# A change to a kernel

A Trainium2 kernel in Tile. Each change is traced through the code before it is run; then its result is given, and at the end why.

## The inputs

From the reference program:

~~~python
D_MODEL = 2048
BATCH = 1
SEQ = 512
DEPTH = 1
HEAD_DIM = 64
RWKV_WIDTH = 3 * D_MODEL // 8
POOL_WIDTH = D_MODEL // 4
SB_WIDTH = D_MODEL - RWKV_WIDTH - POOL_WIDTH
D_MIX = RWKV_WIDTH + POOL_WIDTH + SB_WIDTH
RWKV_HEADS = RWKV_WIDTH // HEAD_DIM
SB_HEADS = SB_WIDTH // HEAD_DIM
DECAY_RANK = 64
ICLR_RANK = 64
POOL_WINDOWS = (2, 4, 8, 16)
POOL_GROUPS = len(POOL_WINDOWS)
POOL_GROUP_WIDTH = POOL_WIDTH // POOL_GROUPS
SB_BLOCK = 128
RMS_EPS = 1e-6
GN_EPS = 64e-5
A_COLS = 4 * RWKV_WIDTH + DECAY_RANK + ICLR_RANK
B_COLS = 2 * POOL_WIDTH
C_COLS = 4 * SB_WIDTH
IN_COLS = A_COLS + B_COLS + C_COLS
kernel_name = "hymba_rwkv7_pool_stickbreak"
_first_inputs = setup_inputs
_narrow_inputs = setup_inputs
~~~

The reference program's inputs, by name, type and shape:

~~~text
x: float32 [1, 512, 2048]
norm_g: float32 [1, 2048]
w_in: float32 [1, 2048, 7296]
mu_a: float32 [1, 3200]
w_up: float32 [1, 64, 768]
w0: float32 [1, 768]
a_up: float32 [1, 64, 768]
a0: float32 [1, 768]
k_k: float32 [1, 768]
k_a: float32 [1, 768]
r_k: float32 [1, 12, 64]
gn_g: float32 [1, 768]
gn_b: float32 [1, 768]
pool_w: float32 [1, 4, 128, 128]
pool_scale: float32 [1, 512]
qn_g: float32 [1, 64]
kn_g: float32 [1, 64]
w_out: float32 [1, 2048, 2048]
~~~

## The kernel

This version passes the check below.

~~~python
import math
from contextlib import ExitStack
import concourse.bass as bass
import concourse.tile as tile
from concourse import mybir
from concourse._compat import with_exitstack
F32 = mybir.dt.float32
F32R = mybir.dt.float32r
AF = mybir.ActivationFunctionType
ALU = mybir.AluOpType
P = 128
D = 2048
T = 512
HD = 64
C = 64
NC_ = T // C
KT = D // P
NPAIR = 6
NPOOL = 4
WINDOWS = (2, 4, 8, 16)
RMS_EPS = 1e-6
GN_EPS = 64e-5
V_G = 0
V_MU = 16
V_W0 = 41
V_A0 = 47
V_KK = 53
V_KA = 59
V_RK = 65
V_GNG = 71
V_GNB = 77
V_PS = 83
V_QN = 87
V_KN = 88
NV = 89
K_ID = 0
K_ONE = 128
K_STRICT = 256
K_INCL = 320
K_ICNT = 384
K_UNIT = 448
NK = 449
NFIRST = 3
BANKS = {"pj": 2, "g": 3, "c": 2, "y": 1}
MARGIN = 1.5
TIGHT = 0.05
AHEAD = 300
EVACUATE = 25
DL = 4.0
def tile_order():
    tiles = [("wdad", 0)]
    for p in range(NPAIR):
        tiles += [("k", p), ("r", p), ("v", p), ("ga", p)]
        tiles += [("cq", p), ("ck", p), ("cv", p), ("cg", p)]
    for g in range(NPOOL):
        tiles += [("pu", g), ("pg", g)]
    return tiles
def tile_column(kind, i):
    rw, dec, pool = 768, 64, 512
    a_cols = 4 * rw + 2 * dec
    base = {
        "r": 0, "k": rw, "v": 2 * rw, "ga": 3 * rw, "wdad": 4 * rw,
        "pu": a_cols, "pg": a_cols + pool,
        "cq": a_cols + 2 * pool, "ck": a_cols + 2 * pool + rw,
        "cv": a_cols + 2 * pool + 2 * rw, "cg": a_cols + 2 * pool + 3 * rw,
    }[kind]
    return base + i * P
TILES = tile_order()
TILE_INDEX = {t: n for n, t in enumerate(TILES)}
MU_TILES = [t for t in TILES if t[0] in ("wdad", "k", "r", "v", "ga")]
MU_INDEX = {t: n for n, t in enumerate(MU_TILES)}
Y_TILE = {("a", i): i for i in range(6)} | {("b", i): 6 + i for i in range(4)} | {("c", i): 10 + i for i in range(6)}
class Pace:
    def __init__(self):
        self.now = 0.0
        self.ready = {}
        self.read = {}
        self.busy = {"dve": [], "act": [], "pool": []}
        self.slots = {}
        self.queue = 0.0
    @staticmethod
    def key(a):
        return a.tensor.name if hasattr(a, "tensor") else a.name
    @staticmethod
    def free(a):
        n = 1
        for e in a.shape[1:]:
            n *= e
        return n
    def place(self, eng, at, cost):
        q = self.busy[eng]
        i, t = 0, at
        for i, (b, e) in enumerate(q):
            if e <= t:
                continue
            if t + cost <= b:
                q.insert(i, (t, t + cost))
                break
            t = e
        else:
            q.append((t, t + cost))
        del q[:-80]
        return t + cost
    def cost(self, eng, f, out, ins):
        n = self.free(out)
        if eng == "act":
            return 0.2 + n * 0.00083
        if eng == "pool":
            if f in ("memset", "affine_select"):
                return 0.2 + n * 0.0015
            return 0.1 + n * 0.0031
        if f == "tensor_tensor_scan":
            n *= 2
        if f in ("tensor_scalar", "memset"):
            n *= 0.5
        return 0.165 + n * 0.00104
    read_psum = frozenset()
    def record(self, eng, f, out, ins):
        at = self.now
        for a in ins:
            at = max(at, self.ready.get(self.key(a), 0.0))
        end = self.place(eng, at, self.cost(eng, f, out, ins))
        self.ready[self.key(out)] = end + 0.12
        for a in ins:
            k = self.key(a)
            self.read[k] = max(self.read.get(k, 0.0), end)
    def matmul(self, out, lhsT, rhs):
        n = self.free(rhs)
        m = self.free(lhsT)
        if rhs.dtype == F32R:
            c = max(n / 2400.0 + 0.010, 0.19 * m / 128)
        else:
            c = max(4 * max(n, 64) / 2400.0, 0.214 if m > 64 else 0.1) * (0.6 if m <= 64 or rhs.shape[0] <= 64 else 1.0)
        self.now += c + 0.004
        self.ready[self.key(out)] = self.now + 0.28
    def transfer(self, out, src):
        at = max(self.now, self.ready.get(self.key(src), 0.0))
        if at < self.now + 1.0:
            at = self.queue = max(at, self.queue) + 0.45
        self.ready[self.key(out)] = at + DL
    def bank(self, tag, bufs, nm):
        q = self.slots.setdefault(tag, [])
        if len(q) >= bufs:
            q.remove(min(q, key=lambda k: self.read.get(k, 1e9)))
        q.append(nm)
    def bank_at(self, tag, bufs):
        q = self.slots.get(tag, [])
        if len(q) < bufs:
            return 0.0
        return min(self.read.get(k, 1e9) for k in q)
class Timed:
    def __init__(self, engine, eng, pace):
        self.engine, self.eng, self.pace = engine, eng, pace
    def __getattr__(self, f):
        call = getattr(self.engine, f)
        if f == "preload_act_table_set":
            return call
        def issue(*args, **kw):
            aps = [a for a in list(args) + list(kw.values()) if hasattr(a, "shape")]
            out = kw["out"] if "out" in kw else args[0]
            ins = [a for a in aps if a is not out]
            if f != "memset":
                self.pace.record(self.eng, f, out, ins)
            return call(*args, **kw)
        return issue
@with_exitstack
def hybrid_trunk_kernel(ctx: ExitStack, tc: tile.TileContext, x, xT, w_in, w_out, vecs, consts, up_w, pool_w, out, tap=None):
    nc = tc.nc
    pace = Pace()
    pe = nc.tensor
    dve, act, pool = Timed(nc.vector, "dve", pace), Timed(nc.scalar, "act", pace), Timed(nc.gpsimd, "pool", pace)
    def dma(out, in_, queue=nc.sync):
        pace.transfer(out, in_)
        queue.dma_start(out=out, in_=in_)
    cp = ctx.enter_context(tc.tile_pool(name="cp", bufs=1))
    hp = ctx.enter_context(tc.tile_pool(name="hp", bufs=1))
    wp = ctx.enter_context(tc.tile_pool(name="wp", bufs=2))
    yp = ctx.enter_context(tc.tile_pool(name="yp", bufs=1))
    rp = ctx.enter_context(tc.tile_pool(name="rp", bufs=1))
    ap = ctx.enter_context(tc.tile_pool(name="ap", bufs=1))
    tp = ctx.enter_context(tc.tile_pool(name="tp", bufs=13))
    dr = ctx.enter_context(tc.tile_pool(name="dr", bufs=2, space=bass.MemoryType.DRAM))
    ps = ctx.enter_context(tc.tile_pool(name="ps", bufs=1, space=bass.MemoryType.PSUM))
    uid = [0]
    def name(s):
        uid[0] += 1
        return f"{s}_{uid[0]}"
    TW = T + 16
    def tmpr(s="tr"):
        return tp.tile([P, TW], F32R, tag="t", name=name(s))[:, 0:T]
    def tmp(s="t", cols=T):
        return tp.tile([P, TW], F32, tag="t", name=name(s))[:, 0:cols]
    def bank(tag, s):
        t = ps.tile([P, 512], F32, tag=tag, bufs=BANKS[tag], name=name(s))
        pace.bank(tag, BANKS[tag], Pace.key(t))
        return t
    def pj():
        return bank("pj", "pj")
    def gb(s="g"):
        return bank("g", s)
    def cb(s="c"):
        return bank("c", s)
    vec = cp.tile([P, NV], F32, name="vec")
    dma(out=vec, in_=vecs)
    kon = cp.tile([P, NK], F32, name="kon")
    ident = kon[:, K_ID:K_ID + P]
    bone = kon[:, K_ONE:K_ONE + P]
    strict = kon[:, K_STRICT:K_STRICT + C]
    incl = kon[:, K_INCL:K_INCL + C]
    unit = kon[:, K_UNIT:K_UNIT + 1]
    ones_c = cp.tile([P, P], F32, name="ones_c")
    dve.memset(ones_c, 1.0)
    bone_r = cp.tile([P, P], F32R, name="bone_r")
    bmean_r = cp.tile([P, P], F32R, name="bmean_r")
    biases = cp.tile([P, 4], F32, name="biases")
    for i, b in enumerate((RMS_EPS, GN_EPS, -0.5, 0.0)):
        dve.memset(biases[:, i:i + 1], b)
    eps_rms, eps_gn, neg_half = biases[:, 0:1], biases[:, 1:2], biases[:, 2:3]
    nvec = cp.tile([P, 14], F32, name="nvec")
    def load_constants():
        dma(out=kon, in_=consts)
        dve.tensor_copy(out=bone_r, in_=bone)
        dve.tensor_scalar(bmean_r, bone, 1.0 / HD, None, ALU.mult)
        dve.tensor_scalar(nvec[:, 0:12], vec[:, V_W0:V_W0 + 12], -1.0, None, ALU.mult)
        dve.tensor_scalar(nvec[:, 12:13], vec[:, V_QN:V_QN + 1], HD ** -0.5, None, ALU.mult)
    amr_flat = rp.tile([P, NC_ * 4 * C], F32, tag="amr", name="amr")
    amr = amr_flat.rearrange("p (c a t) -> p c a t", c=NC_, a=4)
    lt = rp.tile([P, NC_, 2, C], F32, tag="lt", name="lt")
    hh = [hp.tile([P, T], F32R, tag=f"hh{k}", name=f"hh{k}") for k in range(KT)]
    hl = [hp.tile([P, T], F32R, tag=f"hl{k}", name=f"hl{k}") for k in range(KT)]
    rstd = cp.tile([P, T], F32, name="rstd")
    xsum = cp.tile([P, 2, 4], F32, name="xsum")
    warm = ps.tile([P, 512], F32, tag="pj", bufs=BANKS["pj"], name="warm")
    for _ in range(11):
        pe.matmul(warm[:, 0:P], ones_c, ones_c, start=True, stop=True)
    xk = []
    raw0 = {}
    KQ = 4
    for pl, tag, parts in ((ap, "q2", 1), (ap, "k2", 1), (ap, "w30", 1), (rp, "bk", 2), (rp, "bkt", 2), (rp, "rx", 2),
                           (rp, "uv", 2), (None, "amr", 3), (ap, "w20", 1), (ap, "w21", 1)):
        if pl is None:
            xt = amr_flat[:, 0:parts * T].rearrange("p (k t) -> p k t", k=parts)
        else:
            xt = pl.tile([P, parts, T], F32, tag=tag, name=name("x"))
        k = len(xk)
        dma(out=xt, in_=xT[k:k + parts].rearrange("k p t -> p k t"))
        xk += [xt[:, i, :] for i in range(parts)]
        for n in range(NFIRST if len(xk) > 2 else 1):
            j = n if len(xk) > 2 else len(xk) - 1
            kq = 0 if len(xk) < 4 else (len(xk) - 1) // KQ
            if (kq, j) not in raw0:
                raw0[kq, j] = tmp("fr")
                dma(out=raw0[kq, j], in_=w_in[j, :, kq * KQ * P:(kq + 1) * KQ * P])
    def load_h(k):
        g = vec[:, V_G + k:V_G + k + 1]
        act.activation(hh[k], xk[k], AF.Copy, scale=g)
        dve.scalar_tensor_tensor(hl[k], xk[k], g, hh[k].bitcast(F32), ALU.mult, ALU.subtract)
    def row_sums():
        for i in range(8):
            xs = yp.tile([P, D // 2], F32, tag="y12" if i % 2 == 0 else "y14", name=name("xs"))
            dma(out=xs, in_=x[(i // 2) * P:(i // 2 + 1) * P, (i % 2) * (D // 2):(i % 2 + 1) * (D // 2)])
            act.activation(xs, xs, AF.Square, accum_out=xsum[:, i % 2, i // 2:i // 2 + 1])
    def newton_rsqrt(ms, eps, bias, t=None):
        y0 = tmp("y0")
        act.activation(y0, ms, AF.Ln, bias=bias)
        act.activation(y0, y0, AF.Exp, scale=-0.5)
        t = tmp("nt") if t is None else t
        dve.tensor_tensor(t, y0, y0, ALU.mult)
        dve.scalar_tensor_tensor(t, ms, eps, t, ALU.add, ALU.mult)
        dve.tensor_scalar(t, t, -0.5, 1.5, ALU.mult, ALU.add)
        return y0, t
    def emit_rstd():
        rt = cp.tile([P, 3, 4], F32, name="rt")
        ms, y0, t = rt[:, 0, :], rt[:, 1, :], rt[:, 2, :]
        dve.tensor_tensor(ms, xsum[:, 0, :], xsum[:, 1, :], ALU.add)
        dve.tensor_scalar(ms, ms, 1.0 / D, RMS_EPS, ALU.mult, ALU.add)
        act.activation(y0, ms, AF.Ln)
        act.activation(y0, y0, AF.Exp, scale=-0.5)
        dve.tensor_tensor(t, y0, y0, ALU.mult)
        dve.tensor_tensor(t, ms, t, ALU.mult)
        dve.tensor_scalar(t, t, -0.5, 1.5, ALU.mult, ALU.add)
        dve.tensor_tensor(y0, y0, t, ALU.mult)
        dg = tmp("dg")
        for i in range(4):
            dve.tensor_scalar(dg[:, i * P:(i + 1) * P], ident, y0[:, i:i + 1], None, ALU.mult)
        rb = gb("rb")
        pe.matmul(rb, ones_c, dg, start=True, stop=True)
        dve.tensor_copy(out=rstd, in_=rb)
    tasks = []
    def mm(o, lhsT, rhs, start=True, stop=True):
        pe.matmul(o, lhsT, rhs, start=start, stop=stop)
        pace.matmul(o, lhsT, rhs)
    def transpose(o, src):
        pe.transpose(o, src, ident)
        pace.now += 0.11
        pace.ready[Pace.key(o)] = pace.now + 0.28
    def need(*tiles, tag=None, margin=MARGIN):
        def at():
            t = max([pace.ready.get(Pace.key(a), 0.0) for a in tiles] + [0.0])
            return margin + (max(t, pace.bank_at(tag, BANKS[tag])) if tag else t)
        return at
    def soon(*tiles):
        return need(*tiles, margin=-1.5)
    def spawn(gen):
        tasks.append([gen, lambda: 0.0])
    def pump(force=False):
        for t in list(tasks):
            while t in tasks and (force or t[1]() <= pace.now):
                try:
                    t[1] = next(t[0])
                except StopIteration:
                    tasks.remove(t)
                    break
                if t[1] is None:
                    t[1] = lambda: 0.0
                    break
    got = {}
    def split(src):
        h = tmpr("sh")[:, 0:src.shape[-1]]
        l = tmpr("sl")[:, 0:src.shape[-1]]
        act.copy(out=h, in_=src)
        dve.tensor_tensor(l, src, h.bitcast(F32), ALU.subtract)
        return h, l
    def block_sum(o, blocks, parts):
        mm(o, blocks, parts[0], True, False)
        mm(o, blocks, parts[1], False, True)
    HK = KT // 2
    def split_weights(src):
        raw = wp.tile([P, HK * P], F32, tag="raw", bufs=2, name=name("raw"))
        dma(out=raw, in_=src)
        wh = wp.tile([P, HK * P], F32R, tag="wh", name=name("wh"))
        wl = wp.tile([P, HK * P], F32R, tag="wl", name=name("wl"))
        act.copy(out=wh, in_=raw)
        dve.tensor_tensor(wl, raw, wh.bitcast(F32), ALU.subtract)
        return wh, wl
    def three(out_ps, ah, al, bh, bl, first, last):
        mm(out_ps, ah, bh, first, False)
        pump()
        mm(out_ps, ah, bl, False, False)
        pump()
        mm(out_ps, al, bh, False, last)
        pump()
    stream = []
    for n in range(NFIRST, len(TILES)):
        for half in range(2):
            stream.append(w_in[n, :, half * HK * P:(half + 1) * HK * P])
    first_out = len(stream)
    for n in range(4):
        for kk in range(KT // 2):
            stream.append(w_out[n, kk])
    fetched = {}
    def fetch(i):
        if i < len(stream) and i not in fetched:
            with tc.high_priority(offset=AHEAD if i > 1 else 60):
                fetched[i] = split_weights(stream[i])
    def weights(i):
        fetch(i)
        fetch(i + 1)
        return fetched.pop(i)
    def project(n):
        o = pj()
        for half in range(2):
            wh, wl = weights(2 * (n - NFIRST) + half)
            for j in range(HK):
                k = half * HK + j
                sl = slice(j * P, (j + 1) * P)
                three(o, wh[:, sl], wl[:, sl], hh[k], hl[k], k == 0, k == KT - 1)
        return o
    def scaled(o):
        u = tmp("u")
        with tc.high_priority(offset=EVACUATE):
            dve.tensor_tensor(u, o, rstd, ALU.mult)
        return u
    def shifted(o, n, dst=None):
        mu = vec[:, V_MU + MU_INDEX[TILES[n]]:V_MU + MU_INDEX[TILES[n]] + 1]
        u = tmp("u", T + 1)
        pool.memset(u[:, 0:1], 0.0)
        with tc.high_priority(offset=EVACUATE):
            dve.tensor_tensor(u[:, 1:], o, rstd, ALU.mult)
        d = tmp("d")
        pool.tensor_tensor(d, u[:, :T], u[:, 1:], ALU.subtract)
        s = dst if dst is not None else d
        dve.scalar_tensor_tensor(s, d, mu, u[:, 1:], ALU.mult, ALU.add)
        return s
    def sigmoid(src, bias=None, post=None):
        e = tmp("e")
        if bias is None:
            act.activation(e, src, AF.Exp, scale=-1.0)
        else:
            act.activation(e, src, AF.Exp, scale=-1.0, bias=bias)
        pool.tensor_scalar(e, e, 1e18, None, ALU.min)
        act.activation(e, e, AF.Ln, bias=1.0)
        if post is None:
            act.activation(e, e, AF.Exp, scale=-1.0)
        else:
            act.activation(e, e, AF.Exp, scale=-1.0, bias=post)
        return e
    yt = {}
    ypair = {}
    def ytile(branch, i):
        n = Y_TILE[(branch, i)]
        if n >= 12:
            if n - n % 2 not in ypair:
                ypair[n - n % 2] = yp.tile([P, 2 * T], F32, tag=f"y{n - n % 2}", name=f"y{n - n % 2}")
            yt[n] = ypair[n - n % 2][:, n % 2 * T:(n % 2 + 1) * T]
            return yt[n]
        yt[n] = yp.tile([P, T], F32, tag=f"y{n}", name=f"y{n}")
        return yt[n]
    def scratch(slot, s):
        return yp.tile([P, T], F32, tag=f"y{6 + slot}", name=name(s))
    def silu_into(dst, src):
        s = sigmoid(src)
        pool.tensor_tensor(dst, src, s, ALU.mult)
    wd2 = cp.tile([P, T], F32R, name="wd2")
    ad2 = cp.tile([P, T], F32R, name="ad2")
    lo, hi = slice(0, HD), slice(HD, P)
    quad = ((0, lo, hi), (1, hi, lo))
    B = 32
    def rwkv(p):
        col = lambda v: vec[:, v + p:v + p + 1]
        while ("k", p) not in got or (p > 0 and not done.get(("mid", p - 1))):
            yield None
        ks = got.pop(("k", p))
        up = tmp("up", 2 * P)
        dma(out=up, in_=up_w[p])
        uph, upl = split(up)
        sq = tmp("sq")
        act.activation(sq, ks, AF.Square, scale=col(V_KK))
        sqp = split(sq)
        yield need(uph, upl, wd2, tag="g")
        dec = gb("dec")
        mm(dec, uph[:, 0:P], wd2, True, False)
        mm(dec, upl[:, 0:P], wd2, False, True)
        lam = sigmoid(dec, bias=nvec[:, p:p + 1], post=neg_half)
        yield need(ad2, tag="g")
        av = gb("av")
        mm(av, uph[:, P:2 * P], ad2, True, False)
        mm(av, upl[:, P:2 * P], ad2, False, True)
        a = sigmoid(av, bias=nvec[:, 6 + p:7 + p])
        yield need(*sqp, tag="g")
        ss = gb("ss")
        block_sum(ss, bone_r, sqp)
        rn = sq
        dve.tensor_scalar(rn, ss, 1e-24, None, ALU.max)
        act.activation(rn, rn, AF.Ln)
        act.activation(rn, rn, AF.Exp, scale=-0.5)
        c = tmp("c")
        for j in range(NC_):
            cj = slice(j * C, (j + 1) * C)
            dve.tensor_tensor_scan(c[:, cj], unit.to_broadcast([P, C]), lam[:, cj], 0.0, ALU.mult, ALU.add)
        e = tmp("E", NC_ * (C + 1)).rearrange("p (c t) -> p c t", c=NC_)
        pool.memset(e[:, :, 0:1], 1.0)
        c3 = c.rearrange("p (c t) -> p c t", t=C)
        act.activation(e[:, :, 1:], c3, AF.Exp, scale=-1.0)
        ei = lam
        act.activation(ei, c, AF.Exp)
        ei3 = ei.rearrange("p (c t) -> p c t", t=C)
        ec = rp.tile([P, NC_], F32, tag="ec", name=name("ec"))
        pool.tensor_copy(out=ec, in_=e[:, :, C])
        yield soon(rn)
        kkn = rn
        dve.scalar_tensor_tensor(kkn, ks, col(V_KK), rn, ALU.mult, ALU.mult)
        kk3 = kkn.rearrange("p (c t) -> p c t", t=C)
        ba = c
        dve.tensor_tensor(ba, kkn, a, ALU.mult)
        ba3 = ba.rearrange("p (c t) -> p c t", t=C)
        kp = a
        dve.tensor_scalar(a, a, 1.0, col(V_KA), ALU.subtract, ALU.mult)
        dve.scalar_tensor_tensor(kp, a, 1.0, ks, ALU.add, ALU.mult)
        kp3 = kp.rearrange("p (c t) -> p c t", t=C)
        while p > 0 and not done.get(("rwkv", p - 1)):
            yield None
        bk = rp.tile([P, NC_, 2, C], F32, tag="bk", name=name("bk"))
        for h, s, other in quad:
            pool.memset(amr[other, :, h, :], 0.0)
            dve.scalar_tensor_tensor(bk[s, :, h, :], ba3[s], -1.0, ei3[s], ALU.mult, ALU.mult)
            dve.tensor_tensor(bk[s, :, 1 - h, :], kp3[s], ei3[s], ALU.mult)
            dve.tensor_tensor(amr[s, :, h, :], kk3[s], e[s, :, 0:C], ALU.mult)
        while ("r", p) not in got:
            yield None
        rs = got.pop(("r", p))
        r3 = rs.rearrange("p (c t) -> p c t", t=C)
        dve.tensor_tensor(amr[lo, :, 2, :], r3[lo], e[lo, :, 1:], ALU.mult)
        pool.tensor_tensor(amr[hi, :, 3, :], r3[hi], e[hi, :, 1:], ALU.mult)
        m1 = tmp("m1")
        dve.scalar_tensor_tensor(m1, rs, col(V_RK), kp, ALU.mult, ALU.mult)
        yield soon(rs)
        bkt = rp.tile([P, NC_, P], F32, tag="bkt", name=name("bkt"))
        rx = rp.tile([P, NC_, 2, C], F32, tag="rx", name=name("rx"))
        ms = strict.rearrange("p (o t) -> p o t", o=1)
        mi = incl.rearrange("p (o t) -> p o t", o=1)
        for half in range(2):
            cs = slice(4 * half, 4 * half + 4)
            for h, s, other in quad:
                yield need(*([amr_flat, bk] if half == 0 and h == 0 else []), tag="g")
                g = gb("gm")
                for j in range(4):
                    cc = 4 * half + j
                    mm(g[:, j * P:(j + 1) * P], bk[:, cc, :, :], amr[:, cc, h:4:2, :])
                g4 = g.rearrange("p (c a t) -> p c a t", c=4, a=2)
                dve.tensor_tensor(lt[s, cs, h, :], g4[s, :, 0, :], ms[s].to_broadcast([HD, 4, C]), ALU.mult)
                dve.tensor_tensor(amr[other, cs, h, :], g4[other, :, 0, :], ms[other].to_broadcast([HD, 4, C]), ALU.mult)
                dve.tensor_tensor(rx[:, cs, h, :], g4[:, :, 1, :], mi.to_broadcast([P, 4, C]), ALU.mult)
        s1 = dr.tile([32, B, B], F32, tag="s1", name=name("s1"))
        s2 = dr.tile([32, B, B], F32, tag="s2", name=name("s2"))
        s1v = s1.rearrange("(c h b) s t -> s c h b t", h=2, b=2)
        s2v = s2.rearrange("(c h b) s t -> s c h b t", h=2, b=2)
        for h in range(2):
            for b in range(2):
                r0 = h * HD + b * B
                dma(out=s1v[:, :, h, b, :], in_=lt[r0:r0 + B, :, h, b * B:(b + 1) * B])
        for half in range(2):
            yield need(bk, tag="g")
            tr = gb("tr")
            for j in range(4):
                transpose(tr[:, j * P:(j + 1) * P], bk[:, 4 * half + j, :, :])
            act.copy(out=bkt[:, 4 * half:4 * half + 4, :], in_=tr.rearrange("p (c t) -> p c t", c=4))
        nblk = rp.tile([P, B, B], F32, tag="bk", name=name("nblk"))
        xblk = tmp("xblk", 8 * B).rearrange("p (i t) -> p i t", t=B)
        s1r = s1.rearrange("k (i g) t -> g k i t", g=4)
        s2r = s2.rearrange("k (i g) t -> g k i t", g=4)
        for r in range(4):
            dma(out=nblk[r * B:(r + 1) * B], in_=s1)
        dma(out=xblk, in_=s1r)
        yield soon(xblk)
        pr = tmp("pr")
        for j in range(1, B - 1):
            m = B - 1 - j
            ni = (j + 3) // 4
            prv = pr[:, :ni * m].rearrange("p (s t) -> p s t", t=m)
            dve.tensor_tensor(prv, xblk[:, 0:ni, j:j + 1].to_broadcast([P, ni, m]),
                              nblk[:, j:j + 1, j + 1:B].to_broadcast([P, ni, m]), ALU.mult)
            dve.tensor_tensor(xblk[:, 0:ni, j + 1:B], xblk[:, 0:ni, j + 1:B], prv, ALU.add)
            if j % 6 == 0:
                yield soon(xblk)
        for r in range(4):
            dve.memset(xblk.rearrange("p i t -> p (i t)")[r * B:(r + 1) * B, r:8 * B:B + 4], 1.0)
        dma(out=s2r, in_=xblk)
        for h in range(2):
            for b in range(2):
                r0 = h * HD + b * B
                dma(out=lt[r0:r0 + B, :, h, b * B:(b + 1) * B], in_=s2v[:, :, h, b, :])
        while ("v", p) not in got:
            yield None
        vs = got.pop(("v", p))
        m1p = split(m1)
        yield need(*m1p, tag="g")
        bn = gb("bn")
        block_sum(bn, bone_r, m1p)
        bv = scratch(0, "bv")
        dve.tensor_tensor(bv, bn, vs, ALU.mult)
        uv = rp.tile([P, NC_, 2, C], F32, tag="uv", name=name("uv"))
        yield need(vs, tag="g")
        vt = gb("vt")
        for j in range(4):
            transpose(vt[:, j * P:(j + 1) * P], vs[:, j * P:(j + 1) * P])
        vt4 = vt.rearrange("p (c h v) -> p c h v", c=4, h=2)
        for h, dst in ((0, hi), (1, lo)):
            for par, src in ((0, lo), (1, hi)):
                dve.tensor_copy(out=uv[dst, par::2, h, :], in_=vt4[src, :, h, :])
        yield soon(lt)
        xt = tmp("xt", NC_ * B)
        xt3 = xt.rearrange("p (c t) -> p c t", t=B)
        for h in range(2):
            dve.transpose(xt3[h * HD:h * HD + B], lt[h * HD:h * HD + B, :, h, 0:B])
        yield need(xt, tag="g")
        q1 = gb("q1")
        w1 = tmp("w1", NC_ * B)
        for cc in range(NC_):
            for h in range(2):
                r0 = h * HD
                mm(q1[r0 + B:r0 + 2 * B, cc * B:(cc + 1) * B], lt[r0:r0 + B, cc, h, B:C], xt3[r0:r0 + B, cc, :])
        for h in range(2):
            r0 = h * HD + B
            dve.tensor_copy(out=w1[r0:r0 + B, :], in_=q1[r0:r0 + B, :NC_ * B])
        yield need(w1, tag="g")
        q2 = gb("q2")
        for cc in range(NC_):
            for h in range(2):
                r0 = h * HD
                mm(q2[r0:r0 + B, cc * B:(cc + 1) * B], w1[r0 + B:r0 + C, cc * B:(cc + 1) * B], lt[r0 + B:r0 + C, cc, h, B:C])
        for h in range(2):
            r0 = h * HD
            dve.tensor_copy(out=lt[r0:r0 + B, :, h, B:C], in_=q2[r0:r0 + B, :NC_ * B].rearrange("p (c t) -> p c t", t=B))
        done[("mid", p)] = True
        y = scratch(1, "yc")
        for h, s, o in quad:
            pool.memset(uv[s, 0, h, :], 0.0)
        for cc in range(NC_):
            last = cc + 1 == NC_
            yield need(amr_flat, uv, tag="c", margin=TIGHT)
            wus = cb("wus")
            wps, ups, sps = wus[:, 0:P], wus[:, P:P + C], wus[:, 2 * P:3 * P]
            mm(wps, amr[:, cc, 0:2, :], uv[:, cc, :, :])
            wsb = rp.tile([P, C], F32, tag="wsb", bufs=2, name=name("wsb"))
            dve.tensor_copy(out=wsb[lo, :], in_=wps[lo, 0:C])
            dve.tensor_copy(out=wsb[hi, :], in_=wps[hi, C:P])
            if not last:
                se = rp.tile([P, C], F32, tag="se", bufs=2, name=name("se"))
                for h, s, o in quad:
                    pool.tensor_scalar(se[s, :], uv[s, cc, h, :], ec[s, cc:cc + 1], None, ALU.mult)
            yield need(wsb, lt, tag="y" if cc % 4 == 0 else None, margin=TIGHT)
            mm(ups, lt[:, cc, :, :], wsb)
            if cc % 4 == 0:
                ybank = bank("y", "y")
            yps = ybank[:, (cc % 4) * P:(cc % 4 + 1) * P]
            mm(yps, uv[:, cc, :, :], amr[:, cc, 2:4, :], True, False)
            dve.tensor_copy(out=uv[lo, cc, 0, :], in_=ups[lo, :])
            dve.tensor_copy(out=uv[hi, cc, 1, :], in_=ups[hi, :])
            yield need(uv, margin=TIGHT + 0.1)
            if not last:
                mm(sps, bkt[:, cc, :], uv[:, cc, :, :])
                for h, s, o in quad:
                    dve.scalar_tensor_tensor(uv[s, cc + 1, h, :], sps[s, h * C:(h + 1) * C], ec[s, cc:cc + 1], se[s, :], ALU.mult, ALU.add)
            mm(yps, uv[:, cc, :, :], rx[:, cc, :, :], False, True)
            if cc % 4 == 3:
                y4 = ybank.rearrange("p (c h t) -> p c h t", c=4, h=2)
                yo = y[:, (cc - 3) * C:(cc + 1) * C].rearrange("p (c t) -> p c t", t=C)
                for h, s, o in quad:
                    act.copy(out=yo[s], in_=y4[s, :, h, :])
        done[("rwkv", p)] = True
        yp2 = split(y)
        yield need(*yp2, tag="g")
        mu = gb("mu")
        block_sum(mu, bmean_r, yp2)
        dve.tensor_tensor(y, y, mu, ALU.subtract)
        sq = tmp("sq")
        act.activation(sq, y, AF.Square)
        sqp = split(sq)
        yield need(*sqp, tag="g")
        var = gb("var")
        block_sum(var, bmean_r, sqp)
        act.activation(sq, var, AF.Ln, bias=eps_gn)
        act.activation(sq, sq, AF.Exp, scale=-0.5)
        dve.scalar_tensor_tensor(y, y, col(V_GNG), sq, ALU.mult, ALU.mult)
        dve.scalar_tensor_tensor(y, y, col(V_GNB), bv, ALU.add, ALU.add)
        gate = yt[Y_TILE[("a", p)]]
        dve.tensor_tensor(gate, y, gate, ALU.mult)
        done[("gn", p)] = True
    def attention(p):
        qk = []
        for kind, gain, slot in (("cq", nvec[:, 12:13], 2), ("ck", vec[:, V_KN:V_KN + 1], 3)):
            while (kind, p) not in got:
                yield None
            raw = got.pop((kind, p))
            dst = scratch(slot, kind)
            sq = tmp("qs")
            act.activation(sq, raw, AF.Square)
            sqp = split(sq)
            yield need(*sqp, tag="g")
            ms = gb("qm")
            block_sum(ms, bmean_r, sqp)
            y0, t = newton_rsqrt(ms, RMS_EPS, eps_rms, sq)
            dve.scalar_tensor_tensor(raw, raw, gain, y0, ALU.mult, ALU.mult)
            dve.tensor_tensor(dst, raw, t, ALU.mult)
            qk.append(dst)
        q, k = qk
        yield need(q, k)
        kr = tmpr("kr")
        act.copy(out=kr, in_=k)
        klo = tmpr("klo")
        dve.tensor_tensor(klo, k, kr.bitcast(F32), ALU.subtract)
        head = []
        for h in range(2):
            s = slice(h * HD, (h + 1) * HD)
            other = hi if h == 0 else lo
            q2 = ap.tile([P, T], F32R, tag="q2", name=name("q2"))
            k2 = ap.tile([P, T], F32R, tag="k2", name=name("k2"))
            act.copy(out=q2[s, :], in_=q[s, :])
            dve.tensor_tensor(q2[other, :], q[s, :], q2[s, :].bitcast(F32), ALU.subtract)
            dve.tensor_copy(out=k2[s, :], in_=kr[s, :])
            act.copy(out=k2[other, :], in_=k[s, :])
            kl2 = ap.tile([P, T], F32R, tag="kl2", name=name("kl2"))
            pool.tensor_copy(out=kl2[s, :], in_=klo[s, :])
            pool.tensor_copy(out=kl2[other, :], in_=klo[s, :])
            blocks = {}
            for segs, width in ((((3, 0),), 512), (((2, 0), (0, 384)), 512), (((1, 0),), 256)):
                yield need(q2, k2, kl2, tag="g")
                z = gb("z")
                for i, off in segs:
                    mm(z[:, off:off + (i + 1) * P], q2[:, i * P:(i + 1) * P], k2[:, 0:(i + 1) * P], True, False)
                    mm(z[:, off:off + (i + 1) * P], q2[:, i * P:(i + 1) * P], kl2[:, 0:(i + 1) * P], False, True)
                zz = z[:, 0:width]
                n = ap.tile([P, 512], F32, tag="n", bufs=2, name=name("n"))
                n = n[:, 0:width]
                act.activation(n, zz, AF.Abs)
                act.activation(n, n, AF.Exp, scale=-1.0)
                act.activation(n, n, AF.Ln, bias=1.0)
                dve.scalar_tensor_tensor(n, zz, 0.0, n, ALU.max, ALU.add)
                d0 = segs[0][0] * P
                nd = len(segs)
                pat = [[0, nd], [-1, P]] if nd > 1 else [[-1, P]]
                diag = lambda t: t[:, d0:d0 + nd * P].rearrange("p (a t) -> p a t", a=nd) if nd > 1 else t[:, d0:d0 + P]
                pool.affine_select(out=diag(n), in_=diag(n), pattern=pat, compare_op=ALU.is_gt, fill=0.0, base=0, channel_multiplier=1)
                w = ap.tile([P, width], F32, tag=f"w{segs[0][0]}{h}", name=name("w"))
                for i, off in segs:
                    sg = slice(off, off + (i + 1) * P)
                    dve.tensor_tensor_scan(w[:, sg][:, ::-1], unit.to_broadcast([P, (i + 1) * P]), n[:, sg][:, ::-1], 0.0, ALU.mult, ALU.add)
                dve.tensor_tensor(w, zz, w, ALU.subtract)
                pool.affine_select(out=diag(w), in_=diag(w), pattern=pat, compare_op=ALU.is_gt, fill=-1e5, base=0, channel_multiplier=1)
                act.activation(w, w, AF.Exp)
                for i, off in segs:
                    for j in range(i + 1):
                        blocks[(i, j)] = w[:, off + j * P:off + (j + 1) * P]
            head.append(blocks)
            if h == 0:
                while ("cv", p) not in got:
                    yield None
                vs = got.pop(("cv", p))
                yield need(vs, tag="g", margin=MARGIN + 2.0)
                vt = ap.tile([P, 4, P], F32, tag="vt", name=name("vt"))
                vps = gb("vps")
                for j in range(4):
                    transpose(vps[:, j * P:(j + 1) * P], vs[:, j * P:(j + 1) * P])
                act.copy(out=vt, in_=vps.rearrange("p (j c) -> p j c", j=4))
        o = None
        for js, width in (((0,), 512), ((1, 3), 512), ((2,), 256)):
            parts = []
            for h in range(2):
                yield need(*head[h].values(), tag="g", margin=MARGIN + 2.0)
                tps = gb("wT")
                pos = {}
                off = 0
                for j in js:
                    pos[j] = slice(off, off + T - j * P)
                    for i in range(j, 4):
                        transpose(tps[:, off:off + P], head[h][(i, j)])
                        off += P
                home = {(0, 0): "q2", (0, 1): "k2", (1, 0): "kl2", (2, 0): "q2", (2, 1): "k2"}.get((js[0], h))
                wt = ap.tile([P, T], F32, tag=home, name=name("wt"))[:, 0:width] if home else tmp("wt", width)
                (dve.tensor_copy if h == 0 else act.copy)(out=wt, in_=tps[:, 0:width])
                parts.append(wt)
            yield need(*parts, vt, tag="g" if o is None else None)
            if o is None:
                o = gb("o")
            for j in js:
                for h, s in ((0, lo), (1, hi)):
                    mm(o[s, j * P:T], vt[:, j, s], parts[h][:, pos[j]], j == 0, j == 2)
        while ("cg", p) not in got:
            yield None
        y = yt[Y_TILE[("c", p)]]
        dve.tensor_tensor(y, o, y, ALU.mult)
        done[("att", p)] = True
    def pooling(g):
        while ("pu", g) not in got:
            yield None
        u = got.pop(("pu", g))
        win = WINDOWS[g]
        pw = tmp("pw", P)
        dma(out=pw, in_=pool_w[g])
        cur = u
        span = 1
        while span < win:
            nxt = tmp("psum", 16 + T)
            pool.memset(nxt[:, 0:16], 0.0)
            dve.tensor_tensor(nxt[:, 16:], cur[:, 16:], cur[:, 16 - span:16 + T - span], ALU.add)
            cur = nxt
            span *= 2
        d = tmp("pd")
        dve.scalar_tensor_tensor(d, cur[:, 16:], 1.0 / win, u[:, 16:], ALU.mult, ALU.subtract)
        edge = tp.tile([P, 16], F32, tag="edge", bufs=1, name=name("edge"))
        dve.tensor_tensor(edge[:, 0:win], cur[:, 16:16 + win], kon[:, K_ICNT + g * 16:K_ICNT + g * 16 + win], ALU.mult)
        dve.tensor_tensor(d[:, 0:win], edge[:, 0:win], u[:, 16:16 + win], ALU.subtract)
        while ("pg", g) not in got:
            yield None
        yield need(d, pw, tag="g")
        o = gb("po")
        mm(o, pw, d)
        y = yt[Y_TILE[("b", g)]] = got.pop(("pg", g))
        dve.scalar_tensor_tensor(y, o, vec[:, V_PS + g:V_PS + g + 1], y, ALU.mult, ALU.mult)
        done[("pool", g)] = True
    done = {}
    act.preload_act_table_set("natural_log_exp_and_others")
    def finish(n, o):
        kind, i = TILES[n]
        if kind == "wdad":
            wa = shifted(o, n)
            th = act.activation(wa[lo, :], wa[lo, :], AF.Tanh)
            with tc.issue_after(th.ins):
                act.preload_act_table_set("natural_log_exp_and_others")
            act.copy(out=wd2[lo, :], in_=wa[lo, :])
            dve.tensor_tensor(wd2[hi, :], wa[lo, :], wd2[lo, :].bitcast(F32), ALU.subtract)
            act.copy(out=ad2[hi, :], in_=wa[hi, :])
            dve.tensor_tensor(ad2[lo, :], wa[hi, :], ad2[hi, :].bitcast(F32), ALU.subtract)
        elif kind in ("k", "r", "v"):
            got[(kind, i)] = shifted(o, n)
        elif kind == "ga":
            silu_into(ytile("a", i), shifted(o, n))
        elif kind in ("cq", "ck", "cv"):
            got[(kind, i)] = scaled(o)
        elif kind == "cg":
            silu_into(ytile("c", i), scaled(o))
            got[(kind, i)] = True
        elif kind == "pu":
            u = tmp("pu", 16 + T)
            pool.memset(u[:, 0:16], 0.0)
            dve.tensor_tensor(u[:, 16:], o, rstd, ALU.mult)
            got[(kind, i)] = u
        else:
            u = scaled(o)
            silu_into(u, u)
            got[(kind, i)] = u
    first = [bank(("c", "c", "y")[n], "first") for n in range(NFIRST)]
    for kq in range(KT // KQ):
        parts = []
        for j in range(KQ):
            load_h(kq * KQ + j)
            if j < NFIRST:
                raw = raw0[kq, j]
                fh, fl = (yp.tile([P, T], F32R, tag=f"y{6 * (kq % 2) + 2 * j + i}", name=name("first")) for i in range(2))
                act.copy(out=fh, in_=raw)
                dve.tensor_tensor(fl, raw, fh.bitcast(F32), ALU.subtract)
                parts.append((fh, fl))
        for j in range(KQ):
            k = kq * KQ + j
            for n in range(NFIRST):
                sl = slice(j * P, (j + 1) * P)
                three(first[n], parts[n][0][:, sl], parts[n][1][:, sl], hh[k], hl[k], k == 0, k == KT - 1)
    load_constants()
    with tc.high_priority(offset=100):
        row_sums()
    for h, s, other in quad:
        pool.memset(amr[other, :, 2 + h, :], 0.0)
        pool.memset(lt[s, :, 1 - h, :], 0.0)
    def begin():
        yield need(xsum, tag="g")
        emit_rstd()
        for n in range(NFIRST):
            finish(n, first[n])
    spawn(begin())
    for p in range(NPAIR):
        spawn(rwkv(p))
        spawn(attention(p))
    for g in range(NPOOL):
        spawn(pooling(g))
    for n in range(NFIRST, len(TILES)):
        finish(n, project(n))
    order = list(range(6)) + list(range(10, 16)) + list(range(6, 10))
    while len(tasks) > 1:
        pump(True)
    yh, yl = {}, {}
    def split_y(i):
        k = order[i]
        while 6 <= k < 10 and tasks:
            pump(True)
        yh[k] = hp.tile([P, T], F32R, tag=f"hh{i}", name=f"yh{k}")
        yl[k] = hp.tile([P, T], F32R, tag=f"hl{i}", name=f"yl{k}")
        act.copy(out=yh[k], in_=yt[k])
        dve.tensor_tensor(yl[k], yt[k], yh[k].bitcast(F32), ALU.subtract)
    tags = ("c", "c", "y") + ("g",) * 3 + ("pj",) * 2
    used = 0
    for nb in range(4):
        accs = []
        for tb in range(4):
            accs.append(bank(tags[used % 8], "oacc"))
            used += 1
        for i2 in range(KT // 2):
            if nb == 0:
                split_y(2 * i2)
                split_y(2 * i2 + 1)
            wh, wl = weights(first_out + nb * (KT // 2) + i2)
            for tb in range(4):
                ts_ = slice(tb * P, (tb + 1) * P)
                for i in (2 * i2, 2 * i2 + 1):
                    k = order[i]
                    sl = slice((i % 2) * 512, (i % 2) * 512 + 512)
                    three(accs[tb], yh[k][:, ts_], yl[k][:, ts_], wh[:, sl], wl[:, sl], i == 0, i == KT - 1)
        for tb in range(4):
            xr = tmp("xr")
            dma(out=xr, in_=x[tb * P:(tb + 1) * P, nb * 512:(nb + 1) * 512])
            dve.tensor_tensor(xr, accs[tb], xr, ALU.add)
            dma(out=out[tb * P:(tb + 1) * P, nb * 512:(nb + 1) * 512], in_=xr)
    if tap is not None:
        for i in range(KT):
            dma(out=tap[i], in_=yt[i])
def _pack(inputs):
    import numpy as np
    f = {n: np.asarray(a) for n, a in inputs.items()}
    x = np.ascontiguousarray(f["x"][0])
    xT = np.ascontiguousarray(x.T).reshape(KT, P, T)
    w = f["w_in"][0]
    w_in = np.empty((len(TILES), P, KT, P), w.dtype)
    for n, (kind, i) in enumerate(TILES):
        c0 = tile_column(kind, i)
        w_in[n] = w[:, c0:c0 + P].reshape(KT, P, P).transpose(1, 0, 2)
    w_in = w_in.reshape(len(TILES), P, KT * P)
    order = list(range(6)) + list(range(10, 16)) + list(range(6, 10))
    wo = f["w_out"][0].reshape(KT, P, 4, 512)[order]
    w_out = np.ascontiguousarray(wo.reshape(KT // 2, 2, P, 4, 512).transpose(3, 0, 2, 1, 4)).reshape(4, KT // 2, P, 1024)
    vecs = np.zeros((P, NV), x.dtype)
    def put(at, v):
        v = np.asarray(v).reshape(-1, P)
        vecs[:, at:at + v.shape[0]] = v.T
    put(V_G, f["norm_g"][0])
    for n, (kind, i) in enumerate(MU_TILES):
        c0 = tile_column(kind, i)
        put(V_MU + n, f["mu_a"][0][c0:c0 + P])
    put(V_W0, f["w0"][0])
    put(V_A0, f["a0"][0])
    put(V_KK, f["k_k"][0])
    put(V_KA, f["k_a"][0])
    put(V_RK, f["r_k"][0])
    put(V_GNG, f["gn_g"][0])
    put(V_GNB, f["gn_b"][0])
    put(V_PS, f["pool_scale"][0])
    put(V_QN, np.tile(f["qn_g"][0], 2))
    put(V_KN, np.tile(f["kn_g"][0], 2))
    consts = np.zeros((P, NK), np.float32)
    i = np.arange(P)
    consts[:, K_ID:K_ID + P] = np.eye(P)
    consts[:, K_ONE:K_ONE + P] = (i[:, None] // HD) == (i[None, :] // HD)
    t = np.arange(C)
    consts[:, K_STRICT:K_STRICT + C] = (i[:, None] % C) < t[None, :]
    consts[:, K_INCL:K_INCL + C] = (i[:, None] % C) <= t[None, :]
    for g, win in enumerate(WINDOWS):
        consts[:, K_ICNT + 16 * g:K_ICNT + 16 * g + 16] = 1.0 / np.minimum(np.arange(1, 17), win)
    consts[:, K_UNIT] = 1.0
    ups = np.stack([np.tile(f[n][0], (2, 1)).reshape(P, NPAIR, P) for n in ("w_up", "a_up")], axis=2)
    up_w = ups.transpose(1, 0, 2, 3).reshape(NPAIR, P, 2 * P)
    return {
        "x": x, "xT": xT, "w_in": w_in, "w_out": w_out, "vecs": vecs, "consts": consts,
        "up_w": np.ascontiguousarray(up_w), "pool_w": np.ascontiguousarray(f["pool_w"][0]),
    }
def kernel(**inputs):
    import numpy as np
    import concourse.bacc as bacc
    from concourse.bass_utils import run_bass_kernel_spmd
    arrays = _pack(inputs)
    nc = bacc.Bacc("TRN2", target_bir_lowering=False, num_devices=1)
    args = {}
    for n, a in arrays.items():
        args[n] = nc.dram_tensor(f"in_{n}", a.shape, mybir.dt.from_np(a.dtype), kind="ExternalInput").ap()
    out = nc.dram_tensor("out_0", (T, D), F32, kind="ExternalOutput").ap()
    with tile.TileContext(nc) as tc:
        hybrid_trunk_kernel(tc, *args.values(), out)
    r = run_bass_kernel_spmd(nc, [{f"in_{n}": a for n, a in arrays.items()}], core_ids=[0])
    return np.asarray(r.results[0]["out_0"]).reshape(1, T, D)
~~~

## The check

Each version is built for the chip and then run in the instruction-level simulator with its race detector on. The run must end, and the outputs must be finite and agree with the reference within bounds. A version can fail by a data race, a semaphore race, a deadlock, NaN or inf, wrong values, a read of memory that it has not written, or a refusal by the build. The simulator fills memory that was never written with NaN and refuses most reads of bytes that still belong to an earlier tile. Tile gives a tile its slot at its first write; tiles of one tag take their slots in the order in which the code first writes them, while other ready work may be reordered; a deadlock over slots is found when the kernel is built.

## Change 1, to the kernel above

~~~diff
--- before.py
+++ after.py
@@ -46,6 +46,7 @@
 TIGHT = 0.05
 AHEAD = 300
 EVACUATE = 25
+SCAN = 40
 DL = 4.0
 def tile_order():
     tiles = [("wdad", 0)]
@@ -70,6 +71,7 @@
 MU_TILES = [t for t in TILES if t[0] in ("wdad", "k", "r", "v", "ga")]
 MU_INDEX = {t: n for n, t in enumerate(MU_TILES)}
 Y_TILE = {("a", i): i for i in range(6)} | {("b", i): 6 + i for i in range(4)} | {("c", i): 10 + i for i in range(6)}
+Y_ORDER = [0, 1, 2, 3, 4, 10, 11, 12, 13, 14, 6, 7, 8, 9, 5, 15]
 class Pace:
     def __init__(self):
         self.now = 0.0
@@ -416,6 +418,34 @@
     lo, hi = slice(0, HD), slice(HD, P)
     quad = ((0, lo, hi), (1, hi, lo))
     B = 32
+    def inverse(p, s1, s2):
+        nblk = rp.tile([P, B, B], F32, tag="bk", name=name("nblk"))
+        xblk = tmp("xblk", 8 * B).rearrange("p (i t) -> p i t", t=B)
+        s1r = s1.rearrange("k (i g) t -> g k i t", g=4)
+        s2r = s2.rearrange("k (i g) t -> g k i t", g=4)
+        for r in range(4):
+            dma(out=nblk[r * B:(r + 1) * B], in_=s1)
+        dma(out=xblk, in_=s1r)
+        yield soon(xblk)
+        pr = tmp("pr")
+        for j in range(1, B - 1):
+            m = B - 1 - j
+            ni = (j + 3) // 4
+            prv = pr[:, :ni * m].rearrange("p (s t) -> p s t", t=m)
+            dve.tensor_tensor(prv, xblk[:, 0:ni, j:j + 1].to_broadcast([P, ni, m]),
+                              nblk[:, j:j + 1, j + 1:B].to_broadcast([P, ni, m]), ALU.mult)
+            dve.tensor_tensor(xblk[:, 0:ni, j + 1:B], xblk[:, 0:ni, j + 1:B], prv, ALU.add)
+            if j % 3 == 0:
+                yield soon(xblk)
+        for r in range(4):
+            dve.memset(xblk.rearrange("p i t -> p (i t)")[r * B:(r + 1) * B, r:8 * B:B + 4], 1.0)
+        dma(out=s2r, in_=xblk)
+        s2v = s2.rearrange("(c h b) s t -> s c h b t", h=2, b=2)
+        for h in range(2):
+            for b in range(2):
+                r0 = h * HD + b * B
+                dma(out=lt[r0:r0 + B, :, h, b * B:(b + 1) * B], in_=s2v[:, :, h, b, :])
+        done[("inv", p)] = True
     def rwkv(p):
         col = lambda v: vec[:, v + p:v + p + 1]
         while ("k", p) not in got or (p > 0 and not done.get(("mid", p - 1))):
@@ -504,7 +534,6 @@
         s1 = dr.tile([32, B, B], F32, tag="s1", name=name("s1"))
         s2 = dr.tile([32, B, B], F32, tag="s2", name=name("s2"))
         s1v = s1.rearrange("(c h b) s t -> s c h b t", h=2, b=2)
-        s2v = s2.rearrange("(c h b) s t -> s c h b t", h=2, b=2)
         for h in range(2):
             for b in range(2):
                 r0 = h * HD + b * B
@@ -515,31 +544,7 @@
             for j in range(4):
                 transpose(tr[:, j * P:(j + 1) * P], bk[:, 4 * half + j, :, :])
             act.copy(out=bkt[:, 4 * half:4 * half + 4, :], in_=tr.rearrange("p (c t) -> p c t", c=4))
-        nblk = rp.tile([P, B, B], F32, tag="bk", name=name("nblk"))
-        xblk = tmp("xblk", 8 * B).rearrange("p (i t) -> p i t", t=B)
-        s1r = s1.rearrange("k (i g) t -> g k i t", g=4)
-        s2r = s2.rearrange("k (i g) t -> g k i t", g=4)
-        for r in range(4):
-            dma(out=nblk[r * B:(r + 1) * B], in_=s1)
-        dma(out=xblk, in_=s1r)
-        yield soon(xblk)
-        pr = tmp("pr")
-        for j in range(1, B - 1):
-            m = B - 1 - j
-            ni = (j + 3) // 4
-            prv = pr[:, :ni * m].rearrange("p (s t) -> p s t", t=m)
-            dve.tensor_tensor(prv, xblk[:, 0:ni, j:j + 1].to_broadcast([P, ni, m]),
-                              nblk[:, j:j + 1, j + 1:B].to_broadcast([P, ni, m]), ALU.mult)
-            dve.tensor_tensor(xblk[:, 0:ni, j + 1:B], xblk[:, 0:ni, j + 1:B], prv, ALU.add)
-            if j % 6 == 0:
-                yield soon(xblk)
-        for r in range(4):
-            dve.memset(xblk.rearrange("p i t -> p (i t)")[r * B:(r + 1) * B, r:8 * B:B + 4], 1.0)
-        dma(out=s2r, in_=xblk)
-        for h in range(2):
-            for b in range(2):
-                r0 = h * HD + b * B
-                dma(out=lt[r0:r0 + B, :, h, b * B:(b + 1) * B], in_=s2v[:, :, h, b, :])
+        spawn(inverse(p, s1, s2))
         while ("v", p) not in got:
             yield None
         vs = got.pop(("v", p))
@@ -558,6 +563,8 @@
         for h, dst in ((0, hi), (1, lo)):
             for par, src in ((0, lo), (1, hi)):
                 dve.tensor_copy(out=uv[dst, par::2, h, :], in_=vt4[src, :, h, :])
+        while not done.get(("inv", p)):
+            yield None
         yield soon(lt)
         xt = tmp("xt", NC_ * B)
         xt3 = xt.rearrange("p (c t) -> p c t", t=B)
@@ -593,8 +600,9 @@
             wps, ups, sps = wus[:, 0:P], wus[:, P:P + C], wus[:, 2 * P:3 * P]
             mm(wps, amr[:, cc, 0:2, :], uv[:, cc, :, :])
             wsb = rp.tile([P, C], F32, tag="wsb", bufs=2, name=name("wsb"))
-            dve.tensor_copy(out=wsb[lo, :], in_=wps[lo, 0:C])
-            dve.tensor_copy(out=wsb[hi, :], in_=wps[hi, C:P])
+            with tc.high_priority(offset=SCAN):
+                dve.tensor_copy(out=wsb[lo, :], in_=wps[lo, 0:C])
+                dve.tensor_copy(out=wsb[hi, :], in_=wps[hi, C:P])
             if not last:
                 se = rp.tile([P, C], F32, tag="se", bufs=2, name=name("se"))
                 for h, s, o in quad:
@@ -605,13 +613,15 @@
                 ybank = bank("y", "y")
             yps = ybank[:, (cc % 4) * P:(cc % 4 + 1) * P]
             mm(yps, uv[:, cc, :, :], amr[:, cc, 2:4, :], True, False)
-            dve.tensor_copy(out=uv[lo, cc, 0, :], in_=ups[lo, :])
-            dve.tensor_copy(out=uv[hi, cc, 1, :], in_=ups[hi, :])
+            with tc.high_priority(offset=SCAN):
+                dve.tensor_copy(out=uv[lo, cc, 0, :], in_=ups[lo, :])
+                dve.tensor_copy(out=uv[hi, cc, 1, :], in_=ups[hi, :])
             yield need(uv, margin=TIGHT + 0.1)
             if not last:
                 mm(sps, bkt[:, cc, :], uv[:, cc, :, :])
-                for h, s, o in quad:
-                    dve.scalar_tensor_tensor(uv[s, cc + 1, h, :], sps[s, h * C:(h + 1) * C], ec[s, cc:cc + 1], se[s, :], ALU.mult, ALU.add)
+                with tc.high_priority(offset=SCAN):
+                    for h, s, o in quad:
+                        dve.scalar_tensor_tensor(uv[s, cc + 1, h, :], sps[s, h * C:(h + 1) * C], ec[s, cc:cc + 1], se[s, :], ALU.mult, ALU.add)
             mm(yps, uv[:, cc, :, :], rx[:, cc, :, :], False, True)
             if cc % 4 == 3:
                 y4 = ybank.rearrange("p (c h t) -> p c h t", c=4, h=2)
@@ -835,19 +845,17 @@
         spawn(pooling(g))
     for n in range(NFIRST, len(TILES)):
         finish(n, project(n))
-    order = list(range(6)) + list(range(10, 16)) + list(range(6, 10))
-    while len(tasks) > 1:
-        pump(True)
     yh, yl = {}, {}
+    ready = {n: ({"a": "gn", "b": "pool", "c": "att"}[br], i) for (br, i), n in Y_TILE.items()}
     def split_y(i):
-        k = order[i]
-        while 6 <= k < 10 and tasks:
+        k = Y_ORDER[i]
+        while not done.get(ready[k]):
             pump(True)
         yh[k] = hp.tile([P, T], F32R, tag=f"hh{i}", name=f"yh{k}")
         yl[k] = hp.tile([P, T], F32R, tag=f"hl{i}", name=f"yl{k}")
         act.copy(out=yh[k], in_=yt[k])
         dve.tensor_tensor(yl[k], yt[k], yh[k].bitcast(F32), ALU.subtract)
-    tags = ("c", "c", "y") + ("g",) * 3 + ("pj",) * 2
+    tags = ("pj", "pj", "g", "g", "g", "c", "c", "y")
     used = 0
     for nb in range(4):
         accs = []
@@ -862,7 +870,7 @@
             for tb in range(4):
                 ts_ = slice(tb * P, (tb + 1) * P)
                 for i in (2 * i2, 2 * i2 + 1):
-                    k = order[i]
+                    k = Y_ORDER[i]
                     sl = slice((i % 2) * 512, (i % 2) * 512 + 512)
                     three(accs[tb], yh[k][:, ts_], yl[k][:, ts_], wh[:, sl], wl[:, sl], i == 0, i == KT - 1)
         for tb in range(4):
@@ -884,8 +892,7 @@
         c0 = tile_column(kind, i)
         w_in[n] = w[:, c0:c0 + P].reshape(KT, P, P).transpose(1, 0, 2)
     w_in = w_in.reshape(len(TILES), P, KT * P)
-    order = list(range(6)) + list(range(10, 16)) + list(range(6, 10))
-    wo = f["w_out"][0].reshape(KT, P, 4, 512)[order]
+    wo = f["w_out"][0].reshape(KT, P, 4, 512)[Y_ORDER]
     w_out = np.ascontiguousarray(wo.reshape(KT // 2, 2, P, 4, 512).transpose(3, 0, 2, 1, 4)).reshape(4, KT // 2, P, 1024)
     vecs = np.zeros((P, NV), x.dtype)
     def put(at, v):
~~~

### Trace

**Step 1. The hunks.**
- `SCAN = 40`: a priority offset.
- `Y_ORDER`: new order of the 16 y tiles; 5 (rwkv pair 5) and 15 (attention pair 5) come last.
- `inverse(p, s1, s2)`: the block inversion as its own task; tiles `nblk` (tag "bk"), `xblk`, `pr` (tag "t"), DRAM `s1`, `s2`, and `lt`; yields every 3 trips; sets `done[("inv", p)]`.
- `s2v` moves out of `rwkv`; the inline block becomes `spawn(inverse(...))`.
- `rwkv` waits on `("inv", p)` before `yield soon(lt)`.
- Three `high_priority(offset=SCAN)` blocks around VectorE reads of `wus`.
- `while len(tasks) > 1: pump(True)` is removed; `split_y` pumps until its own tile is done.
- `tags` for `oacc` becomes pj, pj, g, g, g, c, c, y.
- `Y_ORDER` is used in the output loop and in `_pack`.

**Step 2. Is the order consistent?** `Y_ORDER` holds 0–4, 10–14, 6–9, 5, 15: sixteen distinct values. `_pack` permutes `w_out` with it and the loop reads `k = Y_ORDER[i]` against weight slice `i % 2` of pair `i2`. `ready` maps 0–5 to "gn", 6–9 to "pool", 10–15 to "att", keys that the tasks set. The values line up.

**Step 3. Is `lt` read before `inverse` writes it?** The first read, `dve.transpose(xt3[...], lt[...])`, is traced after `while not done.get(("inv", p))`, and that flag follows the four DMAs into `lt`. `nblk` takes the single "bk" slot after the last transposes of `bk`, which are traced before the spawn. The next `bk` waits on `("rwkv", p - 1)`, set after the inversion. In `pump`, `list(tasks)` is a copy, so the new task runs on the next call, and `yield None` breaks the inner loop. This part closes on the `done` wait.

**Step 4. The priority blocks.** They change only the order of ready work. The copies from `wps`, `ups`, `sps` keep their operands, and Tile still orders them against the matmuls into `wus`.

**Step 5. What the removed drain guaranteed.** Before, at most one task was alive when the output loop began, and the first accumulators were c, c, y, g. One "g" of three was held, so two remained for the last task. Now nb = 0 takes `tags[0..3]` = pj, pj, g, g. `accs[2]` and `accs[3]` are first written at i2 = 0, in `three(accs[tb], ...)`, and are read only after i2 = 7 by `dve.tensor_tensor(xr, accs[tb], xr, ALU.add)`. `BANKS["g"]` is 3, so from i2 = 0 to the end of nb = 0 a single "g" slot is left for all live tasks. The release of both held slots depends on `yh[5]` and `yh[15]`, hence on `("gn", 5)` and `("att", 5)`.

**Step 6. Which tasks are alive then?** `TILES` has 1 + 48 + 8 = 57 entries; `("cg", 5)` is n = 48, followed by eight projections. Each projection is 48 matmuls at `512/2400 + 0.010 + 0.004` ≈ 0.227, about 11 units, so the eight give about 87 plus the tasks' own matmuls. A pair period is also eight projections.
- `("pg", 3)` enters `got` only at the last `finish`, after the last `pump()` of the projection loop. So `pooling(3)` is certainly alive, and its `o = gb("po")` is still to come.
- The rwkv tasks form a chain: pair p waits for `("mid", p - 1)` and `("rwkv", p - 1)`. One link holds three or four DMA hops of `DL = 4.0`, 60 VectorE instructions of the inversion and 8 chunks of three paced steps, tens of units. `("k", 5)` arrives at n = 41, so `rwkv(5)` has about 15 projections, roughly 170 units. Whether it ends in time depends on the `Pace` totals, which cannot be summed exactly by hand. The placing of 5 and 15 at the end of `Y_ORDER` fits a case where both lag.

**Step 7. How many "g" slots does each live task need at once?**
- `pooling`: `po` is written by `mm(o, pw, d)` and read in the same segment. One slot is enough.
- `rwkv` tail: `mu` is read at once by `dve.tensor_tensor(y, y, mu, ...)`; `var` likewise. Earlier banks `gm`, `tr`, `bn`, `vt`, `q1`, `q2` are also each read in their segment. One slot is enough.
- `attention`: `o = gb("o")` is first written in group `(0,)` and read only at the end by `dve.tensor_tensor(y, o, y, ALU.mult)`. Groups `(1, 3)` and `(2,)` each take `tps = gb("wT")` while `o` is live. Two slots are needed.

With `accs[2]`, `accs[3]` and `o` written, the next `wT` has no slot. `o` is released only after matmuls that read `wt`, copied from that `wT`; the accumulators are released only after `yh[15]`, which needs `o`. That is a cycle.

**Step 8. Is `attention(5)` past its last `wT` by then?** It starts at `("cq", 5)`, n = 45, has `cv` at n = 47, and has about nine projections, some 100 units, afterwards. It traces 2 norm steps, 6 `z` groups and 6 `wT` groups. `need(tag="g")` calls `bank_at`, the minimum of `self.read` over the three queued names, which is finite once any one has been read. Each `z` group costs about 2 units of ScalarE, 2 of GpSimd and 2.5 of VectorE, so the whole task is of the order of 50 to 70 units when engines are free; VectorE also carries the weight splits (2.5 per projection) and rwkv. This estimate suggests that attention may finish in time, but not with certainty.

**Step 9. The pacing after the accumulators enter.** `bank(tags[...], "oacc")` registers in `pace.slots`. `Pace.bank` removes the entry with the smallest read time; unread accumulators count 1e9 and stay. If `o` is the third, `bank_at` gives 1e9, the task stalls until `pump(True)` in `split_y(15)`, and force then traces `gb("wT")` regardless. No line prevents the fourth live tile.

**Step 10. Do the "t" slots close a second cycle?** `inverse` now holds `xblk` and `pr` while `rwkv` goes on with `vs`, `m1`, both halves of `m1p`, and attention holds `kr`, `klo`, `sq`, `sqp`. `m1p` is freed after `block_sum(bn, ...)`, which does not depend on `inverse`. The peak rises by about two tiles against `bufs=13`; the exact peak depends on the pacing. `("pg", g)` tiles also stay in "t" until `split_y(10..13)`, earlier than before in index. A shortage is possible, and it would appear as the same kind of failure.

**Step 11. Later blocks.** nb = 1 takes g, c, c, y and nb = 2 returns to pj, pj, g, g. All tasks are done after `split_y(15)` in nb = 0, since every `ready` key has been awaited, and each block's banks are read before reuse. `hh{i}` slots pass to `yh` after the last projection's reads.

**Step 12. Weighing.** Data flow, operands and indices close. What remains is slot pressure: two of three "g" banks are pinned on results of the last tasks, the drain that protected them is gone, and attention needs two. The cycle forms only if `attention(5)` still has a `wT` group left when the output loop starts, which steps 6 and 8 leave open. The reordering that puts 15 last points to a lagging task, and step 10 adds a second route. The forecast is a slot deadlock found at build, by a modest margin over a pass.

Verdict before the run: it deadlocks (chance of passing: 42 in 100).

### Result

The version passed the check. It also gave the right result on a Trainium2 chip.

## Why change 1 passed

A near version deadlocked:

~~~text
DeadlockException: Deadlock detected!
Tile wus_1304_7991 (needed by I-7992, InstMatmult from kernel.py::292) is waiting for a slot of tag 'c' of pool 'ps' (bufs=2); all of that tag's slots are held by oacc_1277_7714, oacc_1278_7715.
Tile y_1307_8000 (needed by I-8001, InstMatmult from kernel.py::292) is waiting for a slot of tag 'y' of pool 'ps' (bufs=1); all of that tag's slots are held by oacc_1279_7716.
Tile wh_1354_8269 (needed by I-8271, InstTensorCopy from kernel.py::165) is waiting for a slot of tag 'wh' of pool 'wp' (bufs=2); all of that tag's slots are held by wh_1340_8189, wh_1351_8239.
[cut]
~~~

From that version to this one:

~~~diff
--- before.py
+++ after.py
@@ -72,4 +72,5 @@
 MU_INDEX = {t: n for n, t in enumerate(MU_TILES)}
 Y_TILE = {("a", i): i for i in range(6)} | {("b", i): 6 + i for i in range(4)} | {("c", i): 10 + i for i in range(6)}
+Y_ORDER = [0, 1, 2, 3, 4, 10, 11, 12, 13, 14, 6, 7, 8, 9, 5, 15]
 class Pace:
     def __init__(self):
@@ -845,11 +846,9 @@
     for n in range(NFIRST, len(TILES)):
         finish(n, project(n))
-    order = list(range(6)) + list(range(10, 16)) + list(range(6, 10))
-    while len(tasks) > 1:
-        pump(True)
     yh, yl = {}, {}
+    ready = {n: ({"a": "gn", "b": "pool", "c": "att"}[br], i) for (br, i), n in Y_TILE.items()}
     def split_y(i):
-        k = order[i]
-        while 6 <= k < 10 and tasks:
+        k = Y_ORDER[i]
+        while not done.get(ready[k]):
             pump(True)
         yh[k] = hp.tile([P, T], F32R, tag=f"hh{i}", name=f"yh{k}")
@@ -857,5 +856,5 @@
         act.copy(out=yh[k], in_=yt[k])
         dve.tensor_tensor(yl[k], yt[k], yh[k].bitcast(F32), ALU.subtract)
-    tags = ("c", "c", "y") + ("g",) * 3 + ("pj",) * 2
+    tags = ("pj", "pj", "g", "g", "g", "c", "c", "y")
     used = 0
     for nb in range(4):
@@ -872,5 +871,5 @@
                 ts_ = slice(tb * P, (tb + 1) * P)
                 for i in (2 * i2, 2 * i2 + 1):
-                    k = order[i]
+                    k = Y_ORDER[i]
                     sl = slice((i % 2) * 512, (i % 2) * 512 + 512)
                     three(accs[tb], yh[k][:, ts_], yl[k][:, ts_], wh[:, sl], wl[:, sl], i == 0, i == KT - 1)
@@ -894,6 +893,5 @@
         w_in[n] = w[:, c0:c0 + P].reshape(KT, P, P).transpose(1, 0, 2)
     w_in = w_in.reshape(len(TILES), P, KT * P)
-    order = list(range(6)) + list(range(10, 16)) + list(range(6, 10))
-    wo = f["w_out"][0].reshape(KT, P, 4, 512)[order]
+    wo = f["w_out"][0].reshape(KT, P, 4, 512)[Y_ORDER]
     w_out = np.ascontiguousarray(wo.reshape(KT // 2, 2, P, 4, 512).transpose(3, 0, 2, 1, 4)).reshape(4, KT // 2, P, 1024)
     vecs = np.zeros((P, NV), x.dtype)
~~~

The tightest place is the PSUM slots of the first four `oacc` tiles, held from i2 = 0 until `dve.tensor_tensor(xr, accs[tb], xr, ALU.add)`. The rule comes from the code and the message, not from a skill page: they must not fill a tag that a live task still needs.

The near version kept `while len(tasks) > 1: pump(True)` and tags starting c, c, y. A forced pump runs a task to its end unless it yields `None`, so the first kernel's drain finished `rwkv`. The new wait on `("inv", p)` yields `None`: the drain can exit with one `rwkv` task, pair 5 as the end of the chain, ahead of its chunk loop. The message fits: `wus_1304_7991` waits for 'c', held by `oacc_1277_7714` and `oacc_1278_7715`; `y_1307_8000` waits for 'y', held by `oacc_1279_7716`.

`tags = ("pj", "pj", "g", "g", "g", "c", "c", "y")` leaves both "c" slots, the "y" slot and one "g" slot free during nb = 0. `rwkv` and `pooling` read each "g" bank in the segment that writes it, so one suffices. `while not done.get(ready[k])` ends every task within nb = 0, before nb = 1 takes g, c, c, y.

`attention` needs two "g" slots; no line guards that. The trace order is fixed at build, and `attention(5)` was likely past its last `wT`.

The trace in hindsight. Step 12 decided wrongly: "The reordering that puts 15 last points to a lagging task" took an ordering as evidence of timing. Step 8's own estimate, 50 to 70 units of work against some 100 available, favoured a finished `attention(5)`; it also waits on no earlier pair's `done` flag, unlike `rwkv`. The cycle of step 7 remains latent; a pacing that triggers it is not run. The "t" shortage of step 10 did not occur.

Step 5 weighed only "g" ("two remained for the last task") and never asked which task needs "c" and "y". `cb("wus")` and `bank("y", "y")` after the `("inv", p)` wait show that the rotated `tags` remove a cycle.

Step 9 is inexact: "stalls until `pump(True)` in `split_y(15)`". Force applies to all tasks, so the first `split_y` that has to pump would advance attention. Step 8's 2 units of GpSimd per `z` group is about 1 by `Pace.cost`: the two `affine_select` calls cover only the diagonal blocks.

To carry over. When long-lived PSUM accumulators start while generator tasks are still alive, list for every tag the slots left and the peak need of each task that can still be running. Work out from the `yield None` waits which task lags, rather than inferring it from an ordering list.
